# A change to a kernel

A Trainium2 kernel in raw Bass for eight cores. Each change is traced through the code before it is run; then its result is given, and at the end why.

## The inputs

From the reference program:

~~~python
D_MODEL = 2048
BATCH = 4
SEQ = 2048
DEPTH = 1
D_MIX = D_MODEL
ATTN_WIDTH = D_MIX // 2
GMLP_WIDTH = D_MIX - ATTN_WIDTH
ATTN_HEAD_DIM = 128
N_ATTN_HEADS = ATTN_WIDTH // ATTN_HEAD_DIM
DIFF_HALF = ATTN_HEAD_DIM // 2
ROPE_DIM = DIFF_HALF // 4
ROPE_THETA = 500000.0
N_GMLP_HEADS = 8
GMLP_HEAD_DIM = GMLP_WIDTH // N_GMLP_HEADS
CHUNK = 128
Q_BLOCK = 128
QK_WIDTH = N_ATTN_HEADS * 2 * DIFF_HALF
IN_WIDTH = 2 * QK_WIDTH + ATTN_WIDTH + 2 * GMLP_WIDTH
D_FF = 5632
CONV_WIDTH = 3
PLE_DIM = 256
EPS = 1e-6
kernel_name = "hybrid_diffattn_gmlp_convffn_encoder"
def setup_inputs(seed: int = 0) -> dict:
    key = jax.random.key(seed)
    ks = jax.random.split(key, 24)
    f32 = jnp.float32
    nrm = lambda k, shape, s: jax.random.normal(k, shape, f32) * s
    gain = lambda k, shape: 1.0 + 0.05 * jax.random.normal(k, shape, f32)
    L = DEPTH
    x = jax.random.normal(ks[0], (BATCH, SEQ, D_MODEL), f32)
    p = jax.random.normal(ks[1], (DEPTH, BATCH, SEQ, PLE_DIM), f32)
    positions = jnp.broadcast_to(jnp.arange(SEQ, dtype=jnp.int32), (BATCH, SEQ))
    return {
        "x": x,
        "p": p,
        "positions": positions,
        "g_mix": gain(ks[2], (L, D_MODEL)),
        "w_in": nrm(ks[3], (L, D_MODEL, IN_WIDTH), D_MODEL ** -0.5),
        "lambda_q1": nrm(ks[4], (L, DIFF_HALF), 0.1),
        "lambda_k1": nrm(ks[5], (L, DIFF_HALF), 0.1),
        "lambda_q2": nrm(ks[6], (L, DIFF_HALF), 0.1),
        "lambda_k2": nrm(ks[7], (L, DIFF_HALF), 0.1),
        "g_subln": gain(ks[8], (L, ATTN_HEAD_DIM)),
        "gmlp_ln_g": gain(ks[9], (L, GMLP_WIDTH)),
        "gmlp_ln_b": nrm(ks[10], (L, GMLP_WIDTH), 0.02),
        "w_spatial": nrm(ks[11], (L, N_GMLP_HEADS, CHUNK, CHUNK), CHUNK ** -0.5),
        "b_spatial": gain(ks[12], (L, N_GMLP_HEADS, CHUNK)),
        "w_out": nrm(ks[13], (L, D_MIX, D_MODEL), D_MIX ** -0.5),
        "g_ffn": gain(ks[14], (L, D_MODEL)),
        "w_up": nrm(ks[15], (L, D_MODEL, 2 * D_FF), D_MODEL ** -0.5),
        "conv_w": nrm(ks[16], (L, CONV_WIDTH, 2 * D_FF), CONV_WIDTH ** -0.5),
        "conv_b": nrm(ks[17], (L, 2 * D_FF), 0.02),
        "w_down": nrm(ks[18], (L, D_FF, D_MODEL), D_FF ** -0.5),
        "g_ple": gain(ks[19], (L, D_MODEL)),
        "w_ple_gate": nrm(ks[20], (L, D_MODEL, D_MODEL), D_MODEL ** -0.5),
        "w_ple_up": nrm(ks[21], (L, PLE_DIM, D_MODEL), PLE_DIM ** -0.5),
        "g_final": gain(ks[22], (D_MODEL,)),
    }
~~~

## The kernel

This version passes the check below. Parts that the changes do not touch are left out, as marked.

~~~python
import itertools
import math
from contextlib import ExitStack
import numpy as np
import concourse.bass as bass
import concourse.mybir as mybir
from concourse.bass_utils import run_bass_kernel_spmd
F32 = mybir.dt.float32
BF16 = mybir.dt.bfloat16
I32 = mybir.dt.int32
AF = mybir.ActivationFunctionType
ALU = mybir.AluOpType
AX = mybir.AxisListType
D = 2048
S = 2048
NOWN = 1024
DFF = 5632
EPS = 1e-6
TWO_PI = 2.0 * math.pi
NB = 342
BLK = ((0, 342), (342, 342), (684, 342))
NT = 1026
GROUPS = ((0, 15), (15, 15), (30, 14))
OJ = list(range(8, 16)) + list(range(8))
class Sig:
    def __init__(self, sem, known):
        self.sem, self.known, self.n, self.value = sem, known, 0, {}
    def mark(self, key=None, by=1):
        self.n += by
        if key is not None:
            assert key not in self.value, key
            self.value[key] = self.n
        return self.sem, by
    def at(self, key):
        return self.sem, 1 if self.known is None else self.known[key]
def build_nc():
    known = build(None)[1]
    return build(known)[0]
def build(known):
    nc = bass.Bass("TRN2", target_bir_lowering=False, dynamic_dma_scratch_size=4096)
    def din(name, shape, dt=F32):
        return nc.dram_tensor(name, list(shape), dt, kind="ExternalInput").ap()
# ... lines 43 to 67 left out
    y_d = nc.dram_tensor("y", [16, 128, NOWN], F32, kind="ExternalOutput").ap()
    TOTAL = 225000 // 4
    with ExitStack() as es:
        big = es.enter_context(nc.sbuf_tensor("big", [128, TOTAL], F32))
        ps = es.enter_context(nc.psum_tensor("ps", [128, 8, 512], F32))
        sigs = {}
        def sig(name):
            s = Sig(es.enter_context(nc.semaphore(name)), None if known is None else known["sig"][name])
            sigs[name] = s
            return s
        top = [0]
        def carve(nbytes):
            o = top[0]
            top[0] += (nbytes + 31) // 32 * 32
            assert top[0] <= TOTAL * 4, top[0]
            return o
# ... lines 84 to 107 left out
        ZW = carve(6 * 4096)
        ZT = carve(2 * 4128)
        ZR = carve(4128)
        ZRO = carve(4128)
        ZS = carve(3 * 2080)
        onesf = V(carve(512), F32, 128)
        onesb = V(carve(256), BF16, 128)
# ... lines 115 to 126 left out
        ZQ = carve(1376)
# ... lines 128 to 136 left out
        XS = [V(o, F32, 1024) for o in [Z4 + i * 4096 for i in range(4)] + [Z5 + i * 4096 for i in range(4)]]
        SQ = [V(Z6 + i * 4096, F32, 1024) for i in range(2)]
        ACC = [V(Z6 + 8192 + i * 4096, F32, 1024) for i in range(2)]
        TC = V(ZT, F32, 1032)
        TS = V(ZT + 4128, F32, 1032)
        rown = V(ZR, F32, 1032)
        roth = V(ZRO, F32, 1024)
        KS = [V(ZS + i * 2080, BF16, 1040) for i in range(3)]
        KB = [V(ZS + i * 1040, BF16, 512) for i in range(6)]
        RT = [V(Z6 + 8256 + i * 2048, F32, 512) for i in range(4)]
        TO = [V(Z4 + i * 4096, F32, 1024) for i in range(2)]
# ... lines 148 to 156 left out
        SPT = [ut[0][:, 0:512], ut[1][:, 0:512]]
# ... lines 158 to 160 left out
        RQ = [V(ZRO + 640, F32, 342), V(ZRO + 2016, F32, 342)]
        ZH = [Z1 + 4104 * j + 2736 for j in range(8)]
        Pb = [V(o, BF16, 2, NB) for o in [ZT + i * 1368 for i in range(6)] + ZH[0:5] + [ZS + 4104]]
        NP = len(Pb)
        XO = V(ZS, F32, 2, NB)
        OO = V(ZS + 2736, F32, NB)
        qz = [V(o, BF16, 2, NB) for o in (ZRO + 2052, carve(1376))]
        RM = V(ZR + 2 * 1368, F32, NB)
        LA = V(ZR, F32, 2, NB)
        RP = [V(ZRO + i * 684, BF16, NB) for i in range(3)]
        SP3 = [V(o, BF16, NB) for o in (ZH[5], ZH[5] + 684, ZH[6])]
        RS = V(ZH[7], F32, NB)
        hsq = V(ZQ, F32, NB)
        h = V(Z1, F32, 16, NT)
        ZE = Z1 + 65664
# ... lines 176 to 191 left out
        def b3(ap):
            return ap[:, 0:3 * NB].rearrange("p (a b) -> p a b", a=3)
        def h2(j):
            return h[:, j, 0:1024].rearrange("p (a b) -> p a b", a=2)
        WK, WV, WKR, WQ, WO, WFF = 0, 6, 14, 28, 40, 88
# ... lines 197 to 208 left out
        WUP, WDN = {}, {}
# ... lines 210 to 217 left out
        WG = len(wsrc)
        wsrc += [wg_d[t] for t in range(16)]
        NWT = len(wsrc)
        MID = (0, 6, 1, 2, 7, 3, 4, 8, 5, 0, 9, 6, 1, 10, 2, 7, 11, 3, 4, 12, 8, 5, 0, 9, 6)
        def wslot(n):
            if n < 60:
                return n % 6
            if n < 85:
                return MID[n - 60]
            return (n - 84) % 6 if n < WG + 6 else n - WG
        WOFF = [ZW + i * 4096 for i in range(6)] + [Z3 + i * 4096 for i in range(8)] + [Z4 + 20480 + i * 4096 for i in range(2)]
        def wt(n, a=16, b=128):
            return V(WOFF[wslot(n)], BF16, a, b)
# ... lines 231 to 244 left out
        pe_s = sig("pe_scores")
        pe_o = sig("pe_attention_sums")
        pe_w = sig("pe_output_projection")
        pe_u = sig("pe_up")
# ... lines 249 to 270 left out
        def used(n, s, key):
            w_done[n] = (s, key)
        XB = ((xgb, 0, roth, 8), (xgb, 1, roth, 12), (xga, 0, rown, 0), (xga, 1, rown, 4))
        x_src = [xo_d[bk, i] for bk in range(2) for i in range(8)] + [xa_d[bk, i] for bk in range(2) for i in range(8)]
        x_src += [xh_d[i] for i in range(2)]
        MORE = {0: (0, 1, 2, 3), 2: (4,), 3: (5,), 4: (6,), 5: (7,)}
        SQN = [(b, i) for b in range(4) for i in range(1, 8)]
        VBANK = (6, 7, 0, 1, 2, 3)
        TB = ((0, 1, 2), (3, 4, 5))
        units = [(b, hh) for b in range(3) for hh in range(8)]
        TABLE = ["pos", "ang"] + [s + str(i) for i in range(2) for s in "ABCDEFGH"]
        side = [("halo", 0), ("halo", 1)] + [(s, 0) for s in TABLE] + [("norm", 0)] + [(s, 1) for s in TABLE]
        def side_steps(n):
            a = sum(1 + (i + 1) % 2 for i in range(n))
            return side[a:] if n == 31 else side[a:a + 1 + (n + 1) % 2]
        def placed(dst, src, r0, c, x0, n):
            d0 = 64 * c + r0
            return dst[d0:d0 + 8, :, x0:x0 + n], src[64 * c:64 * c + 64, 0:n]
        def vbank_before(n, b):
            return max((m for m in range(n) if VBANK[m % 6] == b), default=None)
        NSTEP = 32 * 24
        LAG = 4
        def behind(s):
            u, hs = s // 32, s % 32
            if hs == 4 and u >= 2:
                return [("sub", u - 2)]
            if hs in (14, 15) and u >= 1:
                return [("row", u - 1, hs - 14)]
            return []
        ring = [i for s in range(NSTEP) for i in [("e", s)] + behind(s)]
        ring += [("sub", 22), ("row", 23, 0), ("row", 23, 1), ("sub", 23)]
        ring_bank = {item: i % 4 for i, item in enumerate(ring)}
        ring_before = {item: ring[i - 4] for i, item in enumerate(ring) if i >= 4}
        assert ring_bank["sub", 22] == 0
        SPATIAL = {24: 0, 8 * 32 + 8: 15}
        SPATIAL.update({32 * u + 8 + 16 * i: 2 * u - 1 + i for u in range(1, 8) for i in range(2)})
        SPATIAL_HALO = 8 * 32 + 20
        FILL = (0, 0, 0, 1, 1, 1, 2, 1, 1, 1, 2, 1, 1, 1, 2, 1)
        proj = [(b, j, n) for b in range(2) for j in range(16) for n in range(16)]
        fills = {}
        at_ = 0
        for s_ in range(9 * 32 + 6, NSTEP + 3):
            n = FILL[(s_ - 3) % 16]
            fills[s_] = proj[at_:at_ + n]
            at_ += n
        assert at_ % 16 == 0 and at_ + 32 == len(proj), at_
        rest = [proj[at_:at_ + 16], proj[at_ + 16:at_ + 32]]
        flush = {}
        ready = []
        for s_ in range(NSTEP + LAG):
            ready += [(b, j) for b, j, n in fills.get(s_, ()) if n == 15]
            if s_ < NSTEP and s_ % 32 in (6, 22) and ready:
                flush[s_] = ready.pop(0)
        flush_end = ready + [(b, j) for r in rest for b, j, n in r if n == 15]
        def obank(b, j):
            return 4 if (b, j) == (1, 15) else 7
        LB = (5, 6, 7, 4, 0, 1)
        DB = ((6, 7), (0, 1), (2, 3), (4, 5))
# ... lines 329 to 334 left out
        GB = ((0, 384), (384, 384), (768, 256))
        POOL_LAST = (34, 38, 42, 45)
        def tensor_program(pe):
            def mm(out, lhsT, rhs, start, stop):
                return pe.matmul(out, lhsT=lhsT, rhs=rhs, start=start, stop=stop)
            def weight(n):
                pe.wait_ge(*w_in[wslot(n)].at(n))
            def key_tile(t, blk, b):
# ... lines 343 to 346 left out
                for kc in range(16):
                    if t == 2 and kc % 2 == 0:
                        pe.wait_ge(*a_x.at(("copy", blk, kc // 2)))
                    elif t == 2:
                        pe.wait_ge(*p_x.at(8 * blk + kc // 2))
                    m = mm(ps[:, b, :], wt(w)[:, kc, :], xg[:, kc, c0:c0 + 512], kc == 0, kc == 15)
                m.then_inc(*pe_k.mark(("k", t, blk)))
                if blk == 3:
                    used(w, pe_k, ("k", t, blk))
            def norm_sums(key, acc, n, tiles, b):
                mm(ps[:, b, 0:n], onesf, acc[:, 0:n], True, True).then_inc(*pe_k.mark(("row", key)))
                for t in range(tiles):
                    m = mm(ps[:, b + 1, t:t + 1], acc[:, t * 128:(t + 1) * 128], onesf[:, 0:1], True, True)
                m.then_inc(*pe_k.mark(("col", key)))
            for blk in range(4):
# ... lines 362 to 372 left out
            def value_bank(n):
                b = VBANK[n % 6]
                m = vbank_before(n, b)
                if m is not None:
                    pe.wait_ge(*a_x.at(("v", m)))
                elif b < 6:
                    pe.wait_ge(*d_x.at(("rest", b + 2, 3)))
                else:
                    pe.wait_ge(*d_x.at(("col", 3)))
                return b
            def value_mm(n, b, kc, half):
                i = n % 16
                xg, t = (xgb, i) if i < 8 else (xga, i - 8)
                return mm(ps[:, b, :], xg[:, kc, t * 128:(t + 1) * 128], wt(WV + 4 * half + kc // 4, 4, 512)[:, kc % 4, :], kc == 0, kc == 15)
            def value_side(n):
                if ("norm", 0) in side_steps(n):
                    pe.wait_ge(*d_x.at(("rest", 7, 3)))
                    pe.wait_ge(*d_x.at("halo_fold"))
                    norm_sums("halo", ACC[1], 2, 1, 4)
# ... lines 392 to 431 left out
            def own_tile(w, t, name):
                weight(w)
                for bi, (x0, n) in enumerate(BLK):
                    for kc in range(16):
                        m = mm(ps[:, TB[t % 2][bi], 0:n], wt(w)[:, kc, :], xga[:, kc, x0:x0 + n], kc == 0, kc == 15)
                m.then_inc(*pe_g.mark((name, t)))
                used(w, pe_g, (name, t))
            pe.wait_ge(*d_x.at(("halo_x", 1)))
            def gate_rows(t):
                if t >= 2:
                    pe.wait_ge(*d_g.at(("u", t - 2)))
                else:
                    pe.wait_ge(*d_x.at(("cos", 3 - t)))
                own_tile((16, 24)[t // 4] + t % 4, t, "u")
            def gate_values(half):
                w = (20, 36)[half]
                for t in range(9):
# ... lines 449 to 454 left out
                    for kc in range(16):
                        if t == 0 and kc % 4 == 0:
                            weight(w + kc // 4)
                        m = mm(ps[:, b, :], xga[:, kc, t * 128:(t + 1) * 128], wt(w + kc // 4, 4, 512)[:, kc % 4, :], kc == 0, kc == 15)
                    m.then_inc(*pe_g.mark(("v", n)))
                    if n == 9:
                        pe.wait_ge(*d_g.at(("q", 7)))
                        pe.wait_ge(*c_in["wsT"].at(0))
                        for i in range(2):
                            mm(ps[:, 4 + i, :], onesb, wsTb[:, 4 * i:4 * i + 4, :].rearrange("p a b -> p (a b)"), True, True).then_inc(
                                *pe_g.mark(("wsum", i)))
                for sx in range(4):
                    used(w + sx, pe_g, ("v", 9 * half + 8))
            for t in range(4):
                gate_rows(t)
# ... lines 470 to 483 left out
            def ring_free(item):
                before = ring_before.get(item)
                if before is None:
                    pe.wait_ge(*d_g.at(("q", 6 if ring_bank[item] < 3 else 7)))
                elif before[0] == "e":
                    pe.wait_ge(*a_e.at(before[1]))
                elif before[0] == "row":
                    pe.wait_ge(*a_n.at(("ln",) + before[1:]))
                else:
                    pe.wait_ge(*a_n.at(("rm_ln", before[1])))
            def scores(s):
                (b, hh), kt, c = units[s // 32], s % 32 // 2, s % 2
                if s % 32 == 0:
                    pe.wait_ge(*d_n.at(("qz", s // 32)))
                if s == 0:
                    for i in range(6):
                        pe.wait_ge(*kb_out[i].at("all"))
                ring_free(("e", s))
                mm(ps[:, ring_bank["e", s], 0:NB], kT[:, hh, kt * 128:(kt + 1) * 128], qz[s // 32 % 2][:, c, :], True, True).then_inc(*pe_s.mark(s))
            def weighted(s):
                (b, hh), kt, c, u = units[s // 32], s % 32 // 2, s % 2, s // 32
                pe.wait_ge(*a_e.at(s))
                if kt == 0 and u:
                    pe.wait_ge(*d_n.at(("xo", u - 1, c)))
                elif kt == 0:
                    pe.wait_ge(*d_g.at(("bias", 7)))
                m = mm(ps[:, 4 + c, 0:NB], Vt[:, kt, hh * 128:(hh + 1) * 128], Pb[s // 2 % NP][:, c, :], kt == 0, kt == 15)
                if kt == 15:
                    m.then_inc(*pe_o.mark(("o", u, c)))
            def row_sums(u, half):
                if half == 0:
                    if u:
                        pe.wait_ge(*d_n.at(("s3", u - 1)))
                    else:
                        pe.wait_ge(*a_g.at(("v", 16)))
                for w in range(16):
                    g = w % 4
                    m = mm(ps[32 * g:32 * g + 32, 6, 0:NB], onesb[:, 0:32], Pb[(16 * u + 8 * half + w // 2) % NP][:, w % 2, :],
                           half == 0 and w < 4, half == 1 and w >= 12)
                m.then_inc(*pe_o.mark(("sum", 2 * u + half)))
            bank7 = [(a_g, ("v", 17))]
            def spatial(n):
                grp, hh = n // 8, n % 8
                pe.wait_ge(*bank7[0][0].at(bank7[0][1]))
                if n == 0:
                    pe.wait_ge(*d_g.at(("vn", 8)))
                for i in range(4):
                    m = mm(ps[:, 7, i * 128:(i + 1) * 128], gel[:, 4 * grp + i, hh * 128:(hh + 1) * 128], wsTb[:, hh, :], True, True)
                m.then_inc(*pe_o.mark(("sp", n)))
                bank7[0] = (d_m, ("sp", n))
            def spatial_halo():
                pe.wait_ge(*bank7[0][0].at(bank7[0][1]))
                for hh in range(8):
                    m = mm(ps[:, 7, 2 * hh:2 * hh + 2], gel[:, 8, hh * 128:(hh + 1) * 128], wsTb[:, hh, 0:2], True, True)
                m.then_inc(*pe_o.mark("sp_halo"))
                bank7[0] = (d_m, "sp_halo")
            def sub_norm(u):
                ring_free(("sub", u))
                pe.wait_ge(*d_n.at(("sq3", u)))
                for n in range(3):
                    m = mm(ps[:, ring_bank["sub", u], 0:NB], onesb, SP3[n], n == 0, n == 2)
                m.then_inc(*pe_o.mark(("sub", u)))
            def row_sum(u, c):
                ring_free(("row", u, c))
                if u == 0:
                    pe.wait_ge(*c_in["sel"].at(0))
                pe.wait_ge(*d_n.at(("s3", u)))
                mm(ps[:, ring_bank["row", u, c], 0:NB], selw[:, c, :], RP[2], True, True).then_inc(*pe_o.mark(("row", u, c)))
            def project(b, j, n):
                kc = (n + 8) % 16
# ... lines 554 to 564 left out
                src = mixA if kc < 8 else mixG
                m = mm(ps[:, bk, 0:NB], wt(w)[:, kc, :], src[:, kc % 8, b * NB:(b + 1) * NB], n == 0, n == 15)
                if n == 15:
                    m.then_inc(*pe_w.mark((b, j)))
# ... lines 569 to 571 left out
            for s in range(NSTEP + LAG):
                u, hs = s // 32, s % 32
                if s < NSTEP:
                    scores(s)
                for b, j, n in fills.get(s, ()):
                    project(b, j, n)
                if s in SPATIAL:
                    spatial(SPATIAL[s])
                if s == SPATIAL_HALO:
                    spatial_halo()
                sa = s - LAG
                if sa >= 0 and sa % 32 not in (0, 1):
                    if sa % 32 in (2, 3):
                        weighted(sa - sa % 32 + 2 * (sa % 32 - 2))
                        weighted(sa - sa % 32 + 2 * (sa % 32 - 2) + 1)
                    else:
                        weighted(sa)
                if hs == 19:
                    row_sums(u, 0)
                if s >= 32 and hs == 4 or s == NSTEP + LAG - 1:
                    row_sums((s - 4) // 32 - (s < NSTEP), 1)
                for item in behind(s):
                    if item[0] == "sub":
                        sub_norm(item[1])
                    else:
                        row_sum(item[1], item[2])
            def last_tile(m_, n0, n1):
                w = WO + 32 + m_
                bk = LB[m_ % 6]
                if n0 == 0:
                    weight(w)
                    if m_ == 0:
                        pe.wait_ge(*d_n.at(("xo", 23, 1)))
                    elif m_ == 1:
                        pe.wait_ge(*d_n.at(("s3", 23)))
                    elif m_ in (2, 3):
# ... lines 608 to 614 left out
                for n in range(n0, n1):
# ... lines 616 to 620 left out
                    src = mixA if kc < 8 else mixG
                    m = mm(ps[:, bk, 0:NB], wt(w)[:, kc, :], src[:, kc % 8, 2 * NB:NT], n == 0, n == 15)
                if n1 == 16:
                    m.then_inc(*pe_w.mark((2, m_)))
# ... lines 625 to 641 left out
            def up_tile(f, w):
# ... lines 643 to 660 left out
                if f == 0:
                    for b in range(3):
# ... lines 663 to 665 left out
                        elif b == 2:
                            pe.wait_ge(*d_f.at(("ss", 0)))
                        mm(ps[:, 6 + b % 2, 0:NB], onesf, acc, True, True).then_inc(*pe_u.mark(("ss", b)))
            f = 0
            dn = 0
# ... lines 671 to 707 left out
            def norm_sum(bk, again, b):
                c0, n = GB[bk]
                mm(ps[:, b, 0:n], onesf, hac3[:, c0:c0 + n], True, True).then_inc(*pe_p.mark(("ss", bk, again)))
            for bk, (c0, n) in enumerate(GB):
                for j in range(16):
# ... lines 713 to 722 left out
                    if j == 3 and bk > 0:
                        pe.wait_ge(*d_p.at(("b", g - 4)))
                        pe.wait_ge(*p_g.at(("sum", bk - 1, 15)))
                        norm_sum(bk - 1, 1, 7)
                    for kc in range(16):
# ... lines 728 to 751 left out
            pe.wait_ge(*d_p.at(("a", 44)))
            pe.wait_ge(*p_g.at(("sum", 2, 13)))
            mm(ps[:, 0, 0:n], onesf, hac3[:, c0:c0 + n], True, False)
            pe.wait_ge(*a_p.at(("sq", 46)))
            mm(ps[:, 0, 0:n], onesf, sqc[0][:, 0:n], False, False)
            pe.wait_ge(*a_p.at(("sq", 47)))
            mm(ps[:, 0, 0:n], onesf, sqc[1][:, 0:n], False, True).then_inc(*pe_p.mark("last"))
        def scalar_program(ac):
            def act(out, in_, func, **kw):
                return ac.activation(out=out, in_=in_, func=func, **kw)
# ... lines 762 to 779 left out
            def norm(key, dst, n, tile, tiles):
                ac.wait_ge(*d_x.at(("row", key)))
                act(dst, dst, AF.Ln).then_inc(*a_x.mark(("row_ln", key)))
                ac.wait_ge(*a_x.at(("row_ln", key)))
                act(dst, dst, AF.Exp, scale=-0.5).then_inc(*a_x.mark(("row", key)))
                tok = rtok[:, tile:tile + tiles]
                ac.wait_ge(*d_x.at(("col", key)))
                act(tok, tok, AF.Ln).then_inc(*a_x.mark(("col_ln", key)))
                ac.wait_ge(*a_x.at(("col_ln", key)))
                act(tok, tok, AF.Exp, scale=-0.5).then_inc(*a_x.mark(("col", key)))
# ... lines 790 to 806 left out
            def value_side(n):
                for what, which in side_steps(n):
                    if what == "halo":
                        ac.wait_ge(*x_in[which].at(32 + which))
                        ac.wait_ge(*d_x.at(("add",) + SQN[26 + which]))
                        act(SQ[which], XS[which], AF.Square).then_inc(*a_x.mark(("sq", "halo", which)))
                    elif what == "norm":
                        norm("halo", rown[:, 1024:1026], 2, 16, 1)
                    elif what[0] == "G":
                        tab = ((TO, (TC, TS))[which][int(what[1])])[:, 0:(1024, NT)[which]]
                        ac.wait_ge(*d_t.at((which, "F" + what[1])))
                        act(tab, angk[:, 0:(1024, NT)[which]], AF.Sin).then_inc(*a_t.mark((which, what)))
            for n in range(32):
                i = n % 16
                T = 8 + i if i < 8 else i - 8
# ... lines 822 to 825 left out
                if n == 0:
                    ac.wait_ge(*d_x.at("lam"))
                half = n // 16
                act(Vt[:, T, half * 512:(half + 1) * 512], ps[:, VBANK[n % 6], :], AF.Copy, scale=rtok[:, T:T + 1]).then_inc(
                    *a_x.mark(("v", n)))
                value_side(n)
            def gate_values(half):
                for t in range(9):
                    n = 9 * half + t
                    T = t if t < 8 else 16
                    ac.wait_ge(*pe_g.at(("v", n)))
                    if n == 8:
                        ac.wait_ge(*a_x.at(("col", "halo")))
                    act(gel[:, t, half * 512:(half + 1) * 512], ps[:, 6 + n % 2, :], AF.Gelu, scale=rtok[:, T:T + 1]).then_inc(
                        *a_g.mark(("v", n)))
            def gate_rows(t):
                ac.wait_ge(*d_g.at(("u", t)))
                act(uT[:, t, 0:NT], ut[t % 2][:, 0:NT], AF.Gelu).then_inc(*a_g.mark(("u", t)))
# ... lines 844 to 853 left out
            def gate_rstd():
                ac.wait_ge(*d_g.at("mr"))
                act(mr, mr, AF.Ln).then_inc(*a_g.mark("mr_ln"))
                ac.wait_ge(*a_g.at("mr_ln"))
                act(mr, mr, AF.Exp, scale=-0.5).then_inc(*a_g.mark("mr"))
            def row_log(u, c):
                ac.wait_ge(*pe_o.at(("row", u, c)))
                if u:
                    ac.wait_ge(*d_n.at(("o", u - 1)))
                else:
                    ac.wait_ge(*d_g.at(("q", 7)))
                act(LA[:, c, :], ps[:, ring_bank["row", u, c], 0:NB], AF.Ln).then_inc(*a_n.mark(("ln", u, c)))
            def row_inverse(u):
                ac.wait_ge(*a_n.at(("ln", u, 1)))
                act(LA, LA, AF.Exp, scale=-1.0).then_inc(*a_n.mark(("inv", u)))
            def sub_log(u):
                if u == 0:
                    ac.wait_ge(*d_c.at("ones"))
                ac.wait_ge(*pe_o.at(("sub", u)))
                act(RM, ps[:, ring_bank["sub", u], 0:NB], AF.Ln, scale=1.0 / 128, bias=epsc).then_inc(*a_n.mark(("rm_ln", u)))
            def sub_rstd(u):
                ac.wait_ge(*a_n.at(("rm_ln", u)))
                act(RM, RM, AF.Exp, scale=-0.5).then_inc(*a_n.mark(("rm", u)))
            hsq_last = [None]
            def square(b, j):
                hd = h[:, j, b * NB:(b + 1) * NB]
                ac.wait_ge(*d_h.at((b, j)))
                if j == 0:
                    act(hacc[:, b * NB:(b + 1) * NB], hd, AF.Square).then_inc(*a_h.mark(("sq", b, j)))
                else:
                    if hsq_last[0]:
                        ac.wait_ge(*d_h.at(("sq",) + hsq_last[0]))
                    act(hsq, hd, AF.Square).then_inc(*a_h.mark(("sq", b, j)))
                    hsq_last[0] = (b, j)
            for s in range(NSTEP):
                u, hs, k = s // 32, s % 32, s // 2
                ac.wait_ge(*pe_s.at(s))
                if s % 2 == 0 and k >= NP and k % 8 == NP % 8:
                    ac.wait_ge(*pe_o.at(("sum", (k - NP) // 8)))
                elif s == 22:
                    ac.wait_ge(*ks_out[1].at(("q", 7)))
                    ac.wait_ge(*ks_out[2].at(("q", 5)))
                act(Pb[k % NP][:, s % 2, :], ps[:, ring_bank["e", s], 0:NB], AF.Exp, scale=0.125).then_inc(*a_e.mark(s))
                if s == 7:
                    gate_rstd()
                for item in behind(s):
                    if item[0] == "sub":
                        sub_log(item[1])
                    else:
                        row_log(item[1], item[2])
                if u >= 2 and hs == 6:
                    sub_rstd(u - 2)
                if u >= 1 and hs == 16:
                    row_inverse(u - 1)
                if s in flush:
# ... lines 909 to 914 left out
            def mlp_rows(j):
                ac.wait_ge(*d_h.at((1, j)))
                act(hg[:, j, 0:2 * NB], h[:, j, 0:2 * NB], AF.Copy, scale=gcols[:, 1, j:j + 1]).then_inc(*a_h.mark(("hg0", j)))
# ... lines 918 to 972 left out
            def final_rstd(bk, again):
                c0, n = GB[bk]
                r = rffn[:, c0:c0 + n]
                ac.wait_ge(*d_p.at(("rstd", bk, again)))
                act(r, r, AF.Ln).then_inc(*a_p.mark(("rstd_ln", bk, again)))
                ac.wait_ge(*a_p.at(("rstd_ln", bk, again)))
                act(r, r, AF.Exp, scale=-0.5).then_inc(*a_p.mark(("rstd", bk, again)))
            def finish(g):
# ... lines 981 to 990 left out
                else:
                    if j >= 3:
                        ac.wait_ge(*p_g.at(("sum", bk, j - 2)))
                    elif bk:
                        ac.wait_ge(*p_g.at(("sum", bk - 1, 16 - j)))
                    act(sqc[j % 2][:, 0:n], hd, AF.Square).then_inc(*a_p.mark(("sq", g)))
                ac.wait_ge(*a_p.at(("sq", g)))
# ... lines 998 to 1018 left out
        def vector_program(ve):
            def tt(out, a, b, op):
                return ve.tensor_tensor(out=out, in0=a, in1=b, op=op)
            def stt(out, a, s, b, op0, op1):
                return ve.scalar_tensor_tensor(out=out, in0=a, scalar=s, in1=b, op0=op0, op1=op1)
            def ts(out, a, s, op):
                return ve.tensor_scalar(out=out, in0=a, scalar1=s, scalar2=None, op0=op)
            def ts2(out, a, s1, s2, op0, op1):
                return ve.tensor_scalar(out=out, in0=a, scalar1=s1, scalar2=s2, op0=op0, op1=op1)
            def copy(out, a):
                return ve.tensor_copy(out=out, in_=a)
            ve.memset(onesf, 1.0).then_inc(*d_c.mark())
            ve.memset(onesb, 1.0).then_inc(*d_c.mark())
            ve.memset(epsc, EPS).then_inc(*d_c.mark("ones"))
            ve.memset(dummy, 1.0).then_inc(*d_p.mark("dummy"))
            def piece(blk, i):
                a = ACC[blk % 2]
                if i == 0:
                    return
                ve.wait_ge(*a_x.at(("sq", blk, i)))
                if i > 1:
                    ve.wait_ge(*d_x.at(("add", blk, i - 1)))
                tt(a, a, SQ[SQN.index((blk, i)) % 2], ALU.add).then_inc(*d_x.mark(("add", blk, i)))
                if i == 7:
                    ve.wait_ge(*d_x.at(("add", blk, 7)))
                    tt(a[:, 0:512], a[:, 0:512], a[:, 512:1024], ALU.add).then_inc(*d_x.mark(("fold", blk)))
            def norm(key, dst, n, tile, tiles, b):
                ve.wait_ge(*pe_k.at(("row", key)))
                ts2(dst, ps[:, b, 0:n], 1.0 / D, EPS, ALU.mult, ALU.add).then_inc(*d_x.mark(("row", key)))
                ve.wait_ge(*pe_k.at(("col", key)))
                ts2(rtok[:, tile:tile + tiles], ps[:, b + 1, 0:tiles], 1.0 / D, EPS, ALU.mult, ALU.add).then_inc(*d_x.mark(("col", key)))
            kb_last = {}
            kb_n = [0]
            def k_slot():
                i = kb_n[0] % 6
                if kb_n[0] >= 6:
                    ve.wait_ge(*kb_out[i].at(kb_n[0] - 6))
                kb_n[0] += 1
                return i
# ... lines 1058 to 1179 left out
            def gate_rows(t):
                b = TB[t % 2][0]
                ve.wait_ge(*pe_g.at(("u", t)))
                if t >= 2:
                    ve.wait_ge(*a_g.at(("u", t - 2)))
                tt(b3(ut[t % 2]), ps[:, b:b + 3, 0:NB], b3(rown), ALU.mult).then_inc(*d_g.mark(("u", t)))
            def gate_stats(n):
                half, t = n // 9, n % 9
                ve.wait_ge(*a_g.at(("v", n)))
                ve.bn_stats(out=bnst[:, t, half, :], in_=gel[:, t, half * 512:(half + 1) * 512]).then_inc(*d_g.mark(("stats", n)))
                if half == 1:
                    ve.wait_ge(*d_g.at(("stats", n)))
                    ve.bn_aggr(out=bnmv[:, t, :], in_=bnst[:, t, :, :].rearrange("p a b -> p (a b)")).then_inc(*d_g.mark(("mean", t)))
# ... lines 1193 to 1214 left out
            def query_pad(u):
                b, hh = units[u]
                if u >= 2:
                    ve.wait_ge(*pe_s.at(32 * (u - 1) - 1))
                if u == 0:
                    for t in (5, 6, 7):
                        ve.wait_ge(*ks_out[(2, 0, 1)[t - 5]].at(("q", t)))
                if u < 2:
                    ve.wait_ge(*d_g.at(("zero", u)))
                for c in range(2):
                    copy(qz[u % 2][64 * c:64 * c + 64, c, :], qT[64 * c:64 * c + 64, hh, b * NB:(b + 1) * NB]).then_inc(
                        *d_n.mark(("qz", u) if c else None))
# ... lines 1227 to 1242 left out
                    ve.wait_ge(*pe_g.at(("wsum", hh // 4)))
                stt(biash[:, hh, :], ps[:, 4 + hh // 4, hh % 4 * 128:hh % 4 * 128 + 128], lncols[:, 1, hh:hh + 1], biash[:, hh, :],
                    ALU.mult, ALU.add).then_inc(*d_g.mark(("bias", hh)))
            for n in range(10, 16):
                gate_stats(n)
            query_pad(0)
            for n in range(16, 18):
                gate_stats(n)
            ve.wait_ge(*d_g.at(("mean", 8)))
            ts(mr, bnmv[:, :, 1], EPS, ALU.add).then_inc(*d_g.mark("mr"))
            ve.wait_ge(*a_g.at("mr"))
            for i in range(9):
                ts2(gel[:, i, :], gel[:, i, :], bnmv[:, i, 0:1], mr[:, i:i + 1], ALU.subtract, ALU.mult).then_inc(*d_g.mark(("vn", i)))
            def split_rows(u):
                src = ps[:, 6, 0:NB]
                ve.wait_ge(*pe_o.at(("sum", 2 * u + 1)))
                if u:
                    ve.wait_ge(*pe_o.at(("row", u - 1, 1)))
                else:
                    ve.wait_ge(*c_in["planes"].at(0))
                copy(RP[0], src).then_inc(*d_n.mark(("s3a", u)))
                ve.wait_ge(*d_n.at(("s3a", u)))
                stt(RS, RP[0], planes[:, 0:1], src, ALU.mult, ALU.add).then_inc(*d_n.mark(("s3b", u)))
                ve.wait_ge(*d_n.at(("s3b", u)))
                copy(RP[1], RS).then_inc(*d_n.mark(("s3c", u)))
                ve.wait_ge(*d_n.at(("s3c", u)))
                stt(RP[2], RP[1], planes[:, 1:2], RS, ALU.mult, ALU.add).then_inc(*d_n.mark(("s3", u)))
            def spatial(n):
                grp, hh = n // 8, n % 8
                sx = SPT[n % 2]
                ve.wait_ge(*pe_o.at(("sp", n)))
                if n >= 2:
                    ve.wait_ge(*d_m.at(("mix", n - 2)))
                else:
                    ve.wait_ge(*d_g.at("rot_s"))
                stt(sx.rearrange("p (a b) -> p a b", a=4), ps[:, 7, :].rearrange("p (a b) -> p a b", a=4), lncols[:, 0, hh:hh + 1],
                    biash[:, hh, :].unsqueeze(1).broadcast_to([128, 4, 128]), ALU.mult, ALU.add).then_inc(*d_m.mark(("sp", n)))
                dst = mixG[:, hh, grp * 512:(grp + 1) * 512]
                ve.wait_ge(*d_m.at(("sp", n)))
                tt(dst, dst, sx, ALU.mult).then_inc(*d_m.mark(("mix", n)))
            def spatial_halo():
                hx = ut[0][:, 0:16].rearrange("p (a b) -> p a b", a=8)
                ve.wait_ge(*pe_o.at("sp_halo"))
                ve.wait_ge(*d_m.at(("mix", 14)))
                tt(hx, ps[:, 7, 0:16].rearrange("p (a b) -> p a b", a=8), lncols[:, 0, :].unsqueeze(2).broadcast_to([128, 8, 2]), ALU.mult).then_inc(
                    *d_m.mark("halo_scale"))
                ve.wait_ge(*d_m.at("halo_scale"))
                tt(hx, hx, biash[:, :, 0:2], ALU.add).then_inc(*d_m.mark("halo_bias"))
                ve.wait_ge(*d_m.at("halo_bias"))
                tt(mixG[:, :, 1024:1026], mixG[:, :, 1024:1026], hx, ALU.mult).then_inc(*d_m.mark("sp_halo"))
            def take_sums(u, c):
                ve.wait_ge(*pe_o.at(("o", u, c)))
                if u and c == 0:
                    ve.wait_ge(*d_n.at(("o", u - 1)))
                copy(XO[:, c, :], ps[:, 4 + c, 0:NB]).then_inc(*d_n.mark(("xo", u, c)))
            def project(b, j):
                hd = h[:, j, b * NB:(b + 1) * NB]
                ve.wait_ge(*pe_w.at((b, j)))
                if b == 0 and j % 2 == 0:
                    ve.wait_ge(*h_in[j // 2].at("first"))
                tt(hd, hd, ps[:, obank(b, j), 0:NB], ALU.add).then_inc(*d_h.mark((b, j)))
            def add_square(b, j):
                ha = hacc[:, b * NB:(b + 1) * NB]
                if j:
                    ve.wait_ge(*a_h.at(("sq", b, j)))
                    if j > 1:
                        ve.wait_ge(*d_h.at(("sq", b, j - 1)))
                    tt(ha, ha, hsq, ALU.add).then_inc(*d_h.mark(("sq", b, j)))
            def combine(u):
                ve.wait_ge(*a_n.at(("inv", u)))
                ve.wait_ge(*d_n.at(("xo", u, 1)))
                tt(OO, XO[:, 0, :], LA[:, 0, :], ALU.mult).then_inc(*d_n.mark())
                stt(LA[:, 1, :], XO[:, 1, :], neglam, LA[:, 1, :], ALU.mult, ALU.mult).then_inc(*d_n.mark(("o2", u)))
                ve.wait_ge(*d_n.at(("o2", u)))
                tt(OO, OO, LA[:, 1, :], ALU.add).then_inc(*d_n.mark(("o", u)))
                ve.wait_ge(*d_n.at(("o", u)))
                tt(RM, OO, OO, ALU.mult).then_inc(*d_n.mark(("oo", u)))
            def split_square(u):
                ve.wait_ge(*d_n.at(("oo", u)))
                if u:
                    ve.wait_ge(*pe_o.at(("sub", u - 1)))
                copy(SP3[0], RM).then_inc(*d_n.mark(("sq3a", u)))
                ve.wait_ge(*d_n.at(("sq3a", u)))
                tt(RS, RM, SP3[0], ALU.subtract).then_inc(*d_n.mark(("sq3b", u)))
                ve.wait_ge(*d_n.at(("sq3b", u)))
                copy(SP3[1], RS).then_inc(*d_n.mark(("sq3c", u)))
                ve.wait_ge(*d_n.at(("sq3c", u)))
                tt(SP3[2], RS, SP3[1], ALU.subtract).then_inc(*d_n.mark(("sq3", u)))
            def mixer_rows(u):
                b, hh = units[u]
                ve.wait_ge(*a_n.at(("rm", u)))
                stt(mixA[:, hh, b * NB:(b + 1) * NB], OO, gsubc, RM, ALU.mult, ALU.mult).then_inc(*d_n.mark(("out", u)))
                ve.wait_ge(*d_n.at(("out", u)))
# ... lines 1336 to 1369 left out
            for j in OJ[5:7]:
                ve.wait_ge(*d_h.at((1, j)))
                ve.wait_ge(*pe_o.at(("o", 23, 1)))
                ts(hg[:, j, 0:2 * NB], h[:, j, 0:2 * NB], gcols[:, 1, j:j + 1], ALU.mult).then_inc(*d_h.mark(("hg", j)))
            mixer_rows(23)
            for b, j in flush_end:
                add_square(b, j)
            def late_add(m_):
                ve.wait_ge(*a_h.at(("late", m_)))
                if m_ > 1:
                    ve.wait_ge(*d_h.at(("late", m_ - 1)))
                tt(hacc2, hacc2, hq[OJ[m_] % 2], ALU.add).then_inc(*d_h.mark(("late", m_) if m_ < 15 else "sums"))
# ... lines 1382 to 1434 left out
            def final_scale(bk, again, b):
                c0, n = GB[bk]
                ts2(rffn[:, c0:c0 + n], ps[:, b, 0:n], 1.0 / D, EPS, ALU.mult, ALU.add).then_inc(*d_p.mark(("rstd", bk, again)))
            fin = []
            def store_ready(g):
                bk, j = g // 16, g % 16
                c0, n = GB[bk]
                hd = h[:, j, c0:c0 + n]
                ve.wait_ge(*a_p.at(("rstd", bk, 1)))
                ve.wait_ge(*a_p.at(("scaled", g)))
                tt(hd, hd, rffn[:, c0:c0 + n], ALU.mult).then_inc(*d_p.mark(("y", g)))
# ... lines 1446 to 1484 left out
        def gpsimd_program(pl):
            def weight(n):
                src, s = wsrc[n], wslot(n)
                before = max((m for m in range(n) if wslot(m) == s), default=None)
                if s >= 6 and 60 <= n < 85 and before is None:
                    pl.wait_ge(*pe_s.at(32 * (11 + s) - 1))
                elif n >= WG + 6:
                    pl.wait_ge(*pe_d.at(47))
                elif before is not None and known is not None:
                    name, value = known["done"][before]
                    pl.wait_ge(sigs[name].sem, value)
                dst = V(WOFF[s], BF16, 2048) if len(src.shape) == 2 else V(WOFF[s], BF16, src.shape[1], 128)
                pl.dma_start(out=dst, in_=src).then_inc(*w_in[s].mark(n, 16))
            def piece(blk, i):
                p = 8 * blk + i
                xg, bk = XB[blk][0], XB[blk][1]
                pl.wait_ge(*x_in[p % 8].at(p))
                if p == 0:
                    pl.wait_ge(*c_in["gcols"].at(0))
                k1 = 2 * i + 1
                pl.tensor_scalar(out=xg[:, k1, bk * 512:bk * 512 + 512], in0=XS[p % 8][:, 512:1024], scalar1=gcols[:, 0, k1:k1 + 1], scalar2=None,
                                 op0=ALU.mult).then_inc(*p_x.mark(p))
            weight(0)
            for i in range(8):
                piece(0, i)
                if i in (2, 4, 5, 6, 7):
                    weight((2, 4, 5, 6, 7).index(i) + 1)
            for blk in range(1, 4):
                for i in range(8):
                    piece(blk, i)
            for n in range(6, 12):
                weight(n)
            pl.dma_start(out=wsTb, in_=wsT_d).then_inc(*c_in["wsT"].mark(0, 16))
            pl.dma_start(out=selw, in_=sel_d).then_inc(*c_in["sel"].mark(0, 16))
            for n in range(12, 94):
                weight(n)
            pl.wait_ge(*pe_o.at(("sum", 47)))
            for i in range(2):
                pl.memset(hf[i][:, 0:1], 0.0).then_inc(*p_f.mark("zero" if i else None))
            for n in range(94, WUP[34] + 8):
                weight(n)
            pl.wait_ge(*pe_d.at(31))
            pl.dma_start(out=pTb, in_=pT_d).then_inc(*c_in["pT"].mark(0, 16))
            pl.dma_start(out=wpu, in_=wpu_d).then_inc(*c_in["wpu"].mark(0, 16))
            for n in range(WUP[34] + 8, NWT):
                weight(n)
            for g in range(46):
                bk, j = g // 16, g % 16
                c0, n = GB[bk]
                if j:
                    total = hac3[:, c0:c0 + n]
                    pl.wait_ge(*a_p.at(("sq", g)))
                    if j > 1:
                        pl.wait_ge(*p_g.at(("sum", bk, j - 1)))
                    pl.tensor_tensor(out=total, in0=total, in1=sqc[j % 2][:, 0:n], op=ALU.add).then_inc(*p_g.mark(("sum", bk, j)))
            c0, n = GB[2]
            for g in POOL_LAST:
                hd = h[:, g % 16, c0:c0 + n]
                pl.wait_ge(*a_p.at(("rstd", 2, 1)))
                pl.wait_ge(*a_p.at(("scaled", g)))
                pl.wait_ge(*d_p.at(("h", g)))
                pl.tensor_tensor(out=hd, in0=hd, in1=rffn[:, c0:c0 + n], op=ALU.mult).then_inc(*p_g.mark(("y", g)))
        def sync_program(sp):
            def const(name, out, in_):
                sp.dma_start(out=out, in_=in_).then_inc(*c_in[name].mark(0, 16))
            def x_piece(p):
                if p >= 8:
                    sp.wait_ge(*a_x.at(("sq", (p - 8) // 8, (p - 8) % 8)))
                    sp.wait_ge(*p_x.at(p - 8))
                if p < 34:
                    sp.dma_start(out=XS[p % 8], in_=x_src[p]).then_inc(*x_in[p % 8].mark(p, 16))
            kb_n = [0]
            def move_keys(r0, blk, key):
                i = kb_n[0] % 6
                col = (1024 if blk < 2 else 0) + XB[blk][1] * 512
                sp.wait_ge(*d_x.at(key))
                for c in range(2):
                    dst, src = placed(kT, KB[i], r0, c, col, 512)
                    sp.dma_start(out=dst, in_=src).then_inc(*kb_out[i].mark(kb_n[0] if c else None, 16))
                kb_n[0] += 1
                if kb_n[0] > 26:
                    kb_out[i].mark("all", 0)
# ... lines 1567 to 1597 left out
            def move_queries(s, r0, t):
                for c in range(2):
                    dst, src = placed(qT, KS[s], r0, c, 0, NT)
                    sp.dma_start(out=dst, in_=src).then_inc(*ks_out[s].mark(("q", t) if c else None, 16))
# ... lines 1602 to 1607 left out
            def residual_first(i):
                sp.dma_start(out=h[:, 2 * i:2 * i + 2, 0:512], in_=src_h[0][i]).then_inc(*h_in[i].mark(None, 16))
                sp.dma_start(out=h[:, 2 * i:2 * i + 2, 512:684], in_=src_h[1][i][:, :, 0:172]).then_inc(*h_in[i].mark("first", 16))
            def residual_last(i):
                sp.wait_ge(*h_in[i].at("first"))
                sp.dma_start(out=h[:, 2 * i:2 * i + 2, 684:1024], in_=src_h[1][i][:, :, 172:512]).then_inc(*h_in[i].mark("last", 16))
            def residual_halo(i):
                src = xh_d[i].rearrange("p (a b) -> p a b", a=8)[:, :, 0:2]
                sp.dma_start(out=h[:, 8 * i:8 * i + 8, 1024:1026], in_=src).then_inc(*hh_in[i].mark("tail", 16))
            for u in range(1, 17):
                if 5 <= u <= 8:
                    continue
                sp.wait_ge(*a_e.at(32 * u + 12))
                if u <= 4:
                    residual_first(u - 1)
                elif u <= 12:
                    if u == 9:
                        sp.wait_ge(*d_m.at("sp_halo"))
                    residual_first(u - 5)
                else:
                    residual_last(u - 9)
            residual_halo(1)
            sp.wait_ge(*pe_o.at(("sum", 47)))
            residual_last(0)
            residual_last(1)
            sp.wait_ge(*pe_o.at(("sub", 23)))
            residual_last(2)
            residual_last(3)
            residual_halo(0)
            for g in list(range(32)) + list(range(32, 48, 2)):
                bk, j = g // 16, g % 16
                c0, n = GB[bk]
                sp.wait_ge(*(p_g if g in POOL_LAST else d_p).at(("y", g)))
                sp.dma_start(out=y_d[j, :, c0:c0 + n], in_=h[:, j, c0:c0 + n]).then_inc(*y_out[j % 4].mark(g, 16))
            for i in range(4):
                sp.wait_ge(*y_out[i].at(44 + i if i % 2 == 0 else 28 + i))
            for i in range(2):
                sp.wait_ge(*y_tail[i].at(45 + 2 * i))
        with nc.Block() as block:
            @block.tensor
            def _(eng):
                tensor_program(eng)
            @block.scalar
            def _(eng):
                scalar_program(eng)
            @block.vector
            def _(eng):
                vector_program(eng)
            @block.gpsimd
            def _(eng):
                gpsimd_program(eng)
            @block.sync
            def _(eng):
                sync_program(eng)
        done = {n: (next(m for m in sigs if sigs[m] is s), s.value[key]) for n, (s, key) in w_done.items()}
    return nc, {"sig": {n: s.value for n, s in sigs.items()}, "done": done}
def make_in_maps(inp):
    x = np.asarray(inp["x"], np.float32)
# ... lines 1666 to 1681 left out
    invf = np.tile(np.repeat((500000.0 ** (-np.arange(0, 16, 2, dtype=np.float32) / 16)).astype(np.float32), 8), 2).reshape(128, 1)
    def ftiles(w):
        n = w.shape[1] // 128
        return ca(w.reshape(16, 128, n, 128).transpose(2, 1, 0, 3).reshape(n, 128, 2048))
    def ttiles(w):
        return ca(w.reshape(4, 4, 128, 2, 512).transpose(3, 0, 2, 1, 4).reshape(2, 4, 128, 2048))
# ... lines 1688 to 1699 left out
    def xpieces(t, n):
        k = 1024 // n
        f = t.T.reshape(16 // k, k, 128, t.shape[0] // n, n)
        return ca(f.transpose(3, 0, 2, 1, 4).reshape(t.shape[0] // n, 16 // k, 128, 1024))
# ... lines 1704 to 1721 left out
def assemble(results):
    out = np.empty((4, S, D), np.float32)
    for c in range(8):
        b, hf = c // 2, c % 2
        y = np.asarray(results[c]["y"], np.float32).reshape(D, NOWN).T
        if hf == 0:
            out[b, :NOWN] = y
        else:
            out[b, NOWN:] = y[::-1]
    return out
def kernel(**inputs):
    nc = build_nc()
    maps = make_in_maps(inputs)
    res = run_bass_kernel_spmd(nc, maps, core_ids=list(range(8)))
    return assemble(res.results)
~~~

## The check

Each version is built for the chip and then run in the instruction-level simulator with its race detector on. The run must end, and the outputs must be finite and agree with the reference within bounds. A version can fail by a data race, a semaphore race, a deadlock, NaN or inf, wrong values, a read of memory that it has not written, or a refusal by the build. The simulator fills memory that was never written with NaN and refuses most reads of bytes that still belong to an earlier tile.

## Change 1, to the kernel above

~~~diff
--- before.py
+++ after.py
@@ -305,6 +305,8 @@
         SPATIAL = {24: 0, 8 * 32 + 8: 15}
         SPATIAL.update({32 * u + 8 + 16 * i: 2 * u - 1 + i for u in range(1, 8) for i in range(2)})
         SPATIAL_HALO = 8 * 32 + 20
+        def bursts(u):
+            return 4 if u < 9 else 16
         FILL = (0, 0, 0, 1, 1, 1, 2, 1, 1, 1, 2, 1, 1, 1, 2, 1)
         proj = [(b, j, n) for b in range(2) for j in range(16) for n in range(16)]
         fills = {}
@@ -510,17 +512,16 @@
                 m = mm(ps[:, 4 + c, 0:NB], Vt[:, kt, hh * 128:(hh + 1) * 128], Pb[s // 2 % NP][:, c, :], kt == 0, kt == 15)
                 if kt == 15:
                     m.then_inc(*pe_o.mark(("o", u, c)))
-            def row_sums(u, half):
-                if half == 0:
+            def row_sums(u, k0, k1):
+                if k0 == 0:
                     if u:
                         pe.wait_ge(*d_n.at(("s3", u - 1)))
                     else:
                         pe.wait_ge(*a_g.at(("v", 16)))
-                for w in range(16):
+                for w in range(2 * k0, 2 * k1):
                     g = w % 4
-                    m = mm(ps[32 * g:32 * g + 32, 6, 0:NB], onesb[:, 0:32], Pb[(16 * u + 8 * half + w // 2) % NP][:, w % 2, :],
-                           half == 0 and w < 4, half == 1 and w >= 12)
-                m.then_inc(*pe_o.mark(("sum", 2 * u + half)))
+                    m = mm(ps[32 * g:32 * g + 32, 6, 0:NB], onesb[:, 0:32], Pb[(16 * u + w // 2) % NP][:, w % 2, :], w < 4, w >= 28)
+                m.then_inc(*pe_o.mark(("sum", 16 * u + k1 - 1)))
             bank7 = [(a_g, ("v", 17))]
             def spatial(n):
                 grp, hh = n // 8, n % 8
@@ -586,10 +587,12 @@
                         weighted(sa - sa % 32 + 2 * (sa % 32 - 2) + 1)
                     else:
                         weighted(sa)
-                if hs == 19:
-                    row_sums(u, 0)
+                done = (hs - 3) // 2
+                if s < NSTEP and hs in (11, 19, 27) and done % bursts(u) == 0:
+                    row_sums(u, done - bursts(u), done)
                 if s >= 32 and hs == 4 or s == NSTEP + LAG - 1:
-                    row_sums((s - 4) // 32 - (s < NSTEP), 1)
+                    v = (s - 4) // 32 - (s < NSTEP)
+                    row_sums(v, 16 - bursts(v), 16)
                 for item in behind(s):
                     if item[0] == "sub":
                         sub_norm(item[1])
@@ -888,8 +891,8 @@
             for s in range(NSTEP):
                 u, hs, k = s // 32, s % 32, s // 2
                 ac.wait_ge(*pe_s.at(s))
-                if s % 2 == 0 and k >= NP and k % 8 == NP % 8:
-                    ac.wait_ge(*pe_o.at(("sum", (k - NP) // 8)))
+                if s % 2 == 0 and k >= NP and (k - NP) % bursts((k - NP) // 16) == 0:
+                    ac.wait_ge(*pe_o.at(("sum", k - NP + bursts((k - NP) // 16) - 1)))
                 elif s == 22:
                     ac.wait_ge(*ks_out[1].at(("q", 7)))
                     ac.wait_ge(*ks_out[2].at(("q", 5)))
@@ -1255,7 +1258,7 @@
                 ts2(gel[:, i, :], gel[:, i, :], bnmv[:, i, 0:1], mr[:, i:i + 1], ALU.subtract, ALU.mult).then_inc(*d_g.mark(("vn", i)))
             def split_rows(u):
                 src = ps[:, 6, 0:NB]
-                ve.wait_ge(*pe_o.at(("sum", 2 * u + 1)))
+                ve.wait_ge(*pe_o.at(("sum", 16 * u + 15)))
                 if u:
                     ve.wait_ge(*pe_o.at(("row", u - 1, 1)))
                 else:
@@ -1518,7 +1521,7 @@
             pl.dma_start(out=selw, in_=sel_d).then_inc(*c_in["sel"].mark(0, 16))
             for n in range(12, 94):
                 weight(n)
-            pl.wait_ge(*pe_o.at(("sum", 47)))
+            pl.wait_ge(*pe_o.at(("sum", 383)))
             for i in range(2):
                 pl.memset(hf[i][:, 0:1], 0.0).then_inc(*p_f.mark("zero" if i else None))
             for n in range(94, WUP[34] + 8):
@@ -1627,7 +1630,7 @@
                 else:
                     residual_last(u - 9)
             residual_halo(1)
-            sp.wait_ge(*pe_o.at(("sum", 47)))
+            sp.wait_ge(*pe_o.at(("sum", 383)))
             residual_last(0)
             residual_last(1)
             sp.wait_ge(*pe_o.at(("sub", 23)))
~~~

### Trace

1. The diff, hunk by hunk.
 - `bursts(u)`: a new helper, 4 for units 0 to 8 and 16 for units 9 to 23.
 - `row_sums(u, k0, k1)`: takes a range of key tiles instead of a half. It reads `Pb` slots, accumulates into bank 6 and marks `("sum", 16 * u + k1 - 1)` on `pe_o`.
 - Tensor loop: bursts at hs 11, 19 and 27 when `done % bursts(u) == 0`, and the closing burst at hs 4 of the next unit, or at the end.
 - Scalar loop: the wait before an exp that reuses a `Pb` slot now follows the burst size.
 - `split_rows`, gpsimd and sync: the key of the last sum becomes `16 * u + 15`, or 383.

2. Size of the ring of weights. `Pb` takes `[ZT + i * 1368 for i in range(6)] + ZH[0:5] + [ZS + 4104]`, which is 6 + 5 + 1 = 12 slots, so `NP` = 12. One slot holds both components of key tile number k = s // 2. Slot k % 12 is rewritten by tile k + 12. A unit has 16 tiles, four more than there are slots.

3. Keys of the marks. For u < 9 the bursts end at k1 = 4, 8, 12 and 16, which gives 16u+3, 16u+7, 16u+11 and 16u+15. For u >= 9 `done` takes 4, 8 and 12, and none is divisible by 16, so only the closing burst `row_sums(v, 0, 16)` runs, with key 16v+15. Does every wait name a marked key? The scalar key for u < 9 is k-12+3 with (k-12) % 4 == 0, which is one of the four forms. For later units k-12 = 16v, so the key is 16v+15. Key 383 is 16*23+15, marked at s = 771, where v = 767 // 32 - 0 = 23. No `KeyError` and no duplicate assertion follows.

4. Early bursts, unit 0. At s = 11, `weighted(7)` precedes `row_sums(0, 0, 4)` in the loop body and has waited `a_e.at(7)`. Tiles 0 to 3 are exps 0 to 7, so every read is of written data. At s = 19 `weighted(15)` covers tiles 4 to 7. At s = 27 `weighted(23)` covers tiles 8 to 11. At s = 36, exps up to 31 have been awaited through `weighted(31)` at s = 35. The reads of these units are ordered.

5. Does the earlier wait for bank 6 block? At s = 11 the tensor queue waits `a_g.at(("v", 16))`. `weighted(7)` has already waited on an exp that the scalar loop issues after its gate work, so this adds no new cycle. For u >= 1 the wait on `("s3", u - 1)` moves from hs 19 to hs 11. `row_sum(u - 1, 0)` waits for the same key at hs 14 in any case. The inputs of `split_rows(u - 1)` are the closing sum at hs 4 and `("row", u - 2, 1)`, issued a unit earlier. Between hs 11 and hs 14 of units 1 to 8 the tensor queue issues scores, weighted sums and this burst, and `fills` begins only at s = 294. The vector loop that orders `split_rows` is left out, so the rest of that order is not shown; the printed lines show no cycle here.

6. Accumulation in bank 6. `w < 4` gives the start flag once to each 32-partition group g = w % 4 at tile 0 or 1, and `w >= 28` gives the stop to each group. By the Trainium skill on PSUM the start clears the bits in the bank for the quadrants written, so the four starts do not disturb each other, and later bursts add onto set bits. Splitting the run into four bursts changes no flag in the middle. This closes.

7. Slot reuse in units 0 to 8. Exp k = 12 (s = 24) waits key 0+3, from the burst at s = 11. Exp k = 16 (s = 32) waits key 7, from s = 19. Exp k = 20 (s = 40) waits key 11, from s = 27. Exp k = 24 (s = 48) waits key 15, from s = 36. Each awaited burst is issued by the tensor queue well before it needs that exp. `weighted` on the same slots precedes its burst in the queue, and matmuls complete in program order by the Trainium skill on TensorE, so the wait covers those readers too. The `elif s == 22` arm is still met, because k = 11 fails `k >= NP`.

8. The border of the units. The last reuse of unit 8: k = 152 (s = 304), k-12 = 140, 140 // 16 = 8, key 143, marked by `row_sums(8, 12, 16)` at s = 292. It is available.

9. First reuse in unit 9. At s = 312, k = 156 and k - 12 = 144; 144 // 16 = 9, `bursts(9)` = 16, 144 % 16 == 0. The scalar queue executes `ac.wait_ge(*pe_o.at(("sum", k - NP + bursts((k - NP) // 16) - 1)))` with key 159. Which instruction marks 159? Only `row_sums(9, 0, 16)`, called with `s >= 32 and hs == 4`, so at s = 324, where v = 320 // 32 - 1 = 9.

10. Can the tensor queue reach s = 324 without exp 312? At s = 316 it starts with `scores(316)`, which calls `ring_free(("e", 316))`. `behind(s)` yields items only at hs 4, 14 and 15, and s = 312 to 316 is hs 24 to 28, so the ring item four before is `("e", 312)`. `pe.wait_ge(*a_e.at(before[1]))` therefore waits for exp 312. The later `weighted(312)` in that step waits for the same exp. The tensor queue stops at s = 316, eight steps ahead of the burst.

11. The cycle is closed. Scalar at s = 312 waits for the sum key 159; tensor must pass s = 316 to issue it; tensor at s = 316 waits for exp 312. Could `pe_o` reach the value of key 159 by other increments? Its value is the count at that mark in tensor order, and all increments on `pe_o` come from the tensor queue in that order, so none before s = 324 reaches it. The wait cannot be met early. The cause is that a burst of 16 tiles needs 16 live slots and 12 exist.

12. Remaining places. `split_rows` waiting on 16u+15 matches the closing mark for every unit, and the waits of gpsimd and sync on key 383 match the last one; both are stuck only behind the cycle. The deadlock does not depend on timing, and units 0 to 8 show no earlier race or stale read in the printed lines. No operand shape or space changes. The forecast is a hang in unit 9, with exp 312 and scores 316 waiting on each other for ever.

Verdict before the run: it deadlocks (chance of passing: 2 in 100).

### Result

The version deadlocked.

~~~text
DeadlockException: Deadlock detected!
simulate(): machine quiescent with 5 timeline(s) still parked — deadlock:
  Core 0: ACT waits for PE, PE waits for ACT.
  Core 0: ACT is stuck at I-15647 (EventSemaphore, just before kernel.py:764): pe_attention_sums (Sem166) is 97 and must be >= 100. PE I-4208 (Matmult, kernel.py:341) would add 1, but comes 37 instructions after I-4171, where PE is stuck; 90 more instructions would add to it.
  Core 0: PE is stuck at I-4171 (EventSemaphore, just before kernel.py:341): act_exp (Sem174) is 312 and must be >= 313. ACT I-15648 (Activation, kernel.py:764) would add 1, but comes 1 instruction after I-15647, where ACT is stuck; 455 more instructions would add to it.
  Core 0: SP is stuck at I-21986 (EventSemaphore, just before kernel.py:1612): act_exp (Sem174) is 312 and must be >= 333. ACT I-15648 (Activation, kernel.py:764) would add 1, but comes 1 instruction after I-15647, where ACT is stuck; 455 more instructions would add to it.
  Core 0: DVE is stuck at I-18729 (EventSemaphore, just before kernel.py:1024): pe_output_projection (Sem167) is 1 and must be >= 2. PE I-4206 (Matmult, kernel.py:341) would add 1, but comes 35 instructions after I-4171, where PE is stuck; 46 more instructions would add to it.
  Core 0: PL is stuck at I-21217 (EventSemaphore, just before kernel.py:1500): pe_output_projection (Sem167) is 1 and must be >= 2. PE I-4206 (Matmult, kernel.py:341) would add 1, but comes 35 instructions after I-4171, where PE is stuck; 46 more instructions would add to it.
~~~

## Trying a fix

Steps 9 to 11 found this fault: ACT stuck at 97 of 100 on `pe_attention_sums` is exp 312 waiting for key 159, while PE needs `act_exp` 313 at `scores(316)`. A burst must fit in 12 slots; 8 is the largest divisor of 16 that does, still coarser than 4.

~~~diff
--- before.py
+++ after.py
@@ -307,5 +307,5 @@
         SPATIAL_HALO = 8 * 32 + 20
         def bursts(u):
-            return 4 if u < 9 else 16
+            return 4 if u < 9 else 8
         FILL = (0, 0, 0, 1, 1, 1, 2, 1, 1, 1, 2, 1, 1, 1, 2, 1)
         proj = [(b, j, n) for b in range(2) for j in range(16) for n in range(16)]
~~~

From unit 9 on, exp 312 waits for key 151, marked at s = 307, and exp 328 waits for key 159, marked at s = 324. The other edges already follow `bursts`: `done` gives 8 at hs 19, and the closing call covers tiles 8 to 15. This is the passing kernel's schedule there, and the first nine units ran through. The remaining risk is a race that the hang hid, or a left-out line using an old sum key. Chance of passing: 93 in 100.

The patched version passed the check.

The run confirms that bursts of 8 from unit 9 on remove the deadlock and that the feared race or stale sum key in a left-out line does not show; a chip was not tried. The patch cures the fault. It gives up the bursts of 16 and keeps those of 4. Lengthening `Pb` is another place, but 16 slots would still block at `scores(324)`; 17 are needed, and room for them is not shown.

## Why change 1 failed

The rule comes from the code: a burst must be issued before the tensor queue needs the exp that waits for it. Before the change, half-unit bursts, the first at hs 19 and the second at hs 4 of the next unit (for the last unit, at the end of the loop), protected every unit.

A chip, not run, would hang too: both waits are semaphore waits in the code, and the Trainium skill on debugging hangs names unsatisfiable waits as a usual cause.

The trace in hindsight. The forecast was right; steps 9 and 10 decided it. One sentence of step 5 is false: "For u >= 1 the wait on `("s3", u - 1)` moves from hs 19 to hs 11" holds only for units 1 to 8. From unit 9 on the only burst with `k0 == 0` is the closing one, so the wait moves later, to that burst. The verdict does not rest on it. Step 5 left open, for want of the vector loop, the order of `split_rows` at the earlier bursts. The failing run settles that doubt as far as progress goes, since units 0 to 8 ran with bursts of 4 and did not block. The patched version keeps those bursts and passes the whole check.

To carry over. When a change enlarges the batch that frees ring slots, compare the batch with the slot count, and find the step at which the consumer issues it against the step at which that queue first needs the producer's blocked item.
